# A change to a kernel

A Trainium2 kernel in raw Bass. Each change is traced through the code before it is run; then its result is given, and at the end why.

## The inputs

From the reference program:

~~~python
D_MODEL = 1024
BATCH = 1
SEQ = 512
DEPTH = 2
GRID_W = 64
CTX_LEN = 256
HEAD_DIM = 64
NORM_EPS = 1e-6
POOL_WIDTH = D_MODEL // 4
POOL_WINDOWS = (2, 4, 8, 16)
POOL_GROUP = POOL_WIDTH // 4
GLA_WIDTH = D_MODEL // 4
GLA_DK = 64
GLA_DV = 64
GLA_HEADS = GLA_WIDTH // GLA_DV
GLA_GATE_RANK = 16
GLA_GATE_NORM = 16.0
GLA_CHUNK = 64
ATTN_WIDTH = D_MODEL // 2
ATTN_Q_HEADS = ATTN_WIDTH // HEAD_DIM
ATTN_KV_HEADS = ATTN_Q_HEADS // 4
ATTN_KV_WIDTH = ATTN_KV_HEADS * HEAD_DIM
Q_BLOCK = 128
ROPE_THETA = 10000.0
MLP_HIDDEN = 4 * D_MODEL
IN_SIZES = (POOL_WIDTH,
            GLA_HEADS * GLA_DK, GLA_HEADS * GLA_DK,
            GLA_WIDTH, GLA_WIDTH,
            GLA_GATE_RANK, GLA_GATE_RANK,
            ATTN_WIDTH, ATTN_KV_WIDTH, ATTN_KV_WIDTH)
IN_WIDTH = sum(IN_SIZES)
MIX_WIDTH = POOL_WIDTH + GLA_WIDTH + ATTN_WIDTH
DEPTH_2 = 1
SSM_EXPAND = 2
SSM_D_INNER = SSM_EXPAND * D_MODEL
SSM_HEAD_DIM = 64
SSM_N_HEADS = SSM_D_INNER // SSM_HEAD_DIM
CONV_K = 4
def setup_inputs(seed=0):
    out = dict(first_inputs(seed))
    for name, value in second_inputs(seed + 1).items():
        if name != "x":
            out[name + "_2"] = value
    return out
def setup_inputs(seed=0):
    import zlib
    import numpy as np
    out = dict(_drawn_inputs(seed))
    spreads = {}
    factors = {'b_gate': 3.379,
     'g_gla': 3.49,
     'g_q': 8.0,
     'g_k': 8.0,
     'norm_mix_post_2': 2.725,
     'ssm_D_2': 7.011}
    for name, (base, spread) in spreads.items():
        noise = np.random.default_rng([zlib.crc32(name.encode()), seed]).standard_normal(out[name].shape)
        drawn = base * np.exp(spread * noise) if base else spread * noise
        out[name] = __import__('jax').numpy.asarray(drawn.astype(out[name].dtype))
    for name, factor in factors.items():
        out[name] = (out[name] * factor).astype(out[name].dtype)
    return out
~~~

## The kernel

This version passes the check below. Parts that the changes do not touch are left out, as marked.

~~~python
from contextlib import ExitStack
import numpy as np
import concourse.bass as bass
from concourse import mybir
P = 128
D = 1024
KT = D // P
HALF = 512
CTX_TILES, LAT_TILES = 2, 4
TILES = CTX_TILES + LAT_TILES
CTX = CTX_TILES * P
LAT = LAT_TILES * P
TOK = TILES * P
HEADS_Q, HEADS_KV, HD = 8, 2, 64
# ... lines 15 to 24 left out
AX = mybir.AxisListType.X
# ... lines 26 to 28 left out
        self.core, self.nc, self.name = core, core.nc, name
# ... lines 30 to 38 left out
    def sb(self, what, shape, dt=F32):
        return self.held.enter_context(self.nc.sbuf_tensor(f"{self.name}_{what}", shape, dt))
# ... lines 41 to 48 left out
        self.core.spent = self.sems
# ... lines 50 to 89 left out
        self.before = 0
# ... lines 91 to 102 left out
    def first(self, sp, n, before=0):
# ... lines 104 to 176 left out
    def sb(name, shape, dt=F32):
        return ctx.enter_context(nc.sbuf_tensor(name, shape, dt))
    c.ps = ctx.enter_context(nc.psum_tensor("banks", [P, 8, HALF], F32))
# ... lines 180 to 183 left out
    c.after = c.const[:, 3 * P:4 * P]
    c.ones = c.const[:, 4 * P:5 * P]
    c.ring.ones = c.ones
# ... lines 187 to 189 left out
    c.eps = c.const[:, 20 * P:20 * P + 1]
    c.eps_k = c.const[:, 20 * P + 1:20 * P + 2]
    c.xl = sb("xl", [P, KT, LAT])
    c.xc = sb("xc", [P, KT, CTX])
    c.sums = sb("sums", [P, TOK + LAT])
# ... lines 195 to 227 left out
    def slab(self, pe, i, u, m, before=0):
# ... lines 229 to 240 left out
    def columns(self, pe, g, before=0):
# ... lines 242 to 251 left out
    def cols_out(self, dve, g, at, before=0):
# ... lines 253 to 263 left out
def modulation_start(c, name, a):
    nc, ring = c.nc, c.ring
    with Stage(c, name) as st:
# ... lines 267 to 269 left out
        sq = st.sb("sq", [P, 4, TOK])
        x_loads, turned, placed, squared, added, cleared = (st.sem(x) for x in ("x_loads", "turned", "placed", "squared", "added", "cleared"))
        with st.block() as block:
# ... lines 273 to 295 left out
            def _(act):
                ring.round_first(act, 0)
                for u in range(16):
                    ring.round_next(act, 0, u)
                    k = u - 4
                    if 0 <= k < KT:
# ... lines 302 to 305 left out
                        flat = c.ps[:, b:b + 2, :].rearrange("p b f -> p (b f)")[:, 0:TOK]
# ... lines 307 to 350 left out
            *(st.sem(x) for x in ("sums", "root_ready", "rec_ready", "diag_ready", "spread")))
def at_of(t):
    return (t - CTX_TILES if t >= CTX_TILES else t + LAT_TILES) * P
def norm_apply(c, name, n, first):
    nc = c.nc
    tiles = list(range(first, TILES))
    both = first == 0
    with Stage(c, name) as st:
        root, rec, diag, sums, root_ready, rec_ready, diag_ready, spread = row_roots(c, name, st)
# ... lines 360 to 363 left out
        with st.block() as block:
# ... lines 365 to 385 left out
            def _(dve):
# ... lines 387 to 391 left out
                def scale(k):
# ... lines 393 to 413 left out
def final_norm_apply(c, name):
# ... lines 415 to 417 left out
    with Stage(c, name) as st:
        root, rec, diag, sums, root_ready, rec_ready, diag_ready, spread = row_roots(c, name, st)
# ... lines 420 to 425 left out
        with st.block() as block:
# ... lines 427 to 446 left out
            def _(dve):
# ... lines 448 to 464 left out
                def scale(k):
# ... lines 466 to 504 left out
def projection(c, name, l, a, step):
    nc, ring = c.nc, c.ring
    tiles = list(range(TILES))
    with Stage(c, name) as st:
# ... lines 509 to 514 left out
        with st.block() as block:
# ... lines 516 to 550 left out
            def _(act):
                ring.round_first(act, 0)
                for u in range(16 * step):
                    piece = u // step
                    if u % step == 0 and piece < 4:
                        ring.wait_used(act, 0, u)
                        nc.scalar.activation(c.gqk[:, piece, CTX:], c.ps[:, 2 * (piece % 3), :], ACT.Copy,
                                             scale=HD ** -0.5 if piece < 2 else 1.0).then_inc(qk_read, 1)
# ... lines 559 to 641 left out
def gla(c, name, l, a, first):
    nc = c.nc
    C = TILES
    s0 = first * P
    nb = C - first
    with Stage(c, name) as st:
        sb, sem = st.sb, st.sem
# ... lines 649 to 661 left out
        S = r3[:, 0:5 * 512].rearrange("p (c d f) -> p c d f", c=5, d=4)
        o = r2[:, 0:C * 256].rearrange("p (t h e) -> p t h e", t=C, h=4)
        gg = r2[:, C * 256:].rearrange("p (t h e) -> p t h e", t=C, h=4)
        sq = r1[:, 0:C * 256]
# ... lines 666 to 674 left out
        o_full, o_read, o_sq, o_root, gated = (sem(x) for x in ("o_full", "o_read", "o_sq", "o_root", "gated"))
# ... lines 676 to 678 left out
        with st.block() as block:
# ... lines 680 to 747 left out
            def _(act):
# ... lines 749 to 764 left out
                for t in range(C):
                    for dp in range(4):
                        col = t * P + last_col[dp // 2]
                        last = nc.scalar.activation(kd[:, dp, t * P:(t + 1) * P], bT[:, dp, t * P:(t + 1) * P], ACT.Exp,
                                                    scale=-1.0, bias=bT[:, dp, col:col + 1])
# ... lines 770 to 895 left out
def attention(c, name, l, a, update_ctx):
# ... lines 897 to 899 left out
    C = TILES
    units = [(h, t) for t in range(first, C) for h in range(HEADS_Q)]
    with Stage(c, name) as st:
        sb, sem = st.sb, st.sem
        sq = sb("sq", [P, C, nqk * HD])
        stat = sb("stat", [P, 3, C * nqk])
# ... lines 906 to 913 left out
        loads, squared, root, step, qk_ready, turned, placed = (sem(x) for x in
# ... lines 915 to 1085 left out
        last = product3(nc, c.ps[:, b, :], w[:, k * P:(k + 1) * P], x[:, k, lat], k == 0, k == KT - 1)
# ... lines 1087 to 1090 left out
def out_product(c, name, first, step):
    nc, ring = c.nc, c.ring
    both = first == 0
    n = TOK if both else LAT
    with Stage(c, name) as st:
        ring.fourth_pair(st)
        sq = st.sb("sq", [P, 2, TOK])
        read, squared, added, cleared = (st.sem(x) for x in ("read", "squared", "added", "cleared"))
        mods = Modulation(c, st)
        with st.block() as block:
# ... lines 1101 to 1130 left out
            def _(dve):
                def add(j):
                    dve.wait_ge(squared, j + 2)
                    dve.wait_ge(added, j + 1)
                    nc.vector.tensor_tensor(c.acc[:, 0:n], c.acc[:, 0:n], sq[:, j % 2, 0:n], ALU.add).then_inc(added, 1)
# ... lines 1136 to 1157 left out
def post_product(c, name, y):
    nc, ring = c.nc, c.ring
    with Stage(c, name) as st:
        ring.fourth_pair(st)
        sq = st.sb("sq", [P, 2, LAT])
        placed, squared, added, cleared = (st.sem(x) for x in ("placed", "squared", "added", "cleared"))
        with st.block() as block:
# ... lines 1165 to 1175 left out
            def _(act):
                ring.round_first(act, 0)
                for j in range(8):
# ... lines 1179 to 1182 left out
                    nc.scalar.activation(sq[:, j % 2, :], c.ps[:, j % 4, :], ACT.Square).then_inc(squared, 1)
                    nc.scalar.activation(y[:, j, :], c.ps[:, j % 4, :], ACT.Copy).then_inc(placed, 1)
# ... lines 1185 to 1189 left out
            def _(dve):
                nc.vector.memset(c.acc, 0.0).then_inc(cleared, 1)
                dve.wait_ge(cleared, 2)
                for j in range(8):
                    dve.wait_ge(squared, j + 2)
                    dve.wait_ge(added, j + 1)
                    nc.vector.tensor_tensor(c.acc[:, 0:LAT], c.acc[:, 0:LAT], sq[:, j % 2, :], ALU.add).then_inc(added, 1)
                dve.wait_ge(added, 9)
    ring.close()
def post_residual(c, name, m, y, post, out=None):
    nc = c.nc
    s = slice(CTX_TILES, TILES)
    with Stage(c, name) as st:
        root, rec, diag, sums, root_ready, rec_ready, diag_ready, spread = row_roots(c, name, st)
        gate = st.sb("gate", [P, KT])
        grown, moved = st.sem("grown"), st.sem("moved")
        if out is None:
            sq = st.sb("sq", [P, 2, LAT])
# ... lines 1208 to 1211 left out
        with st.block() as block:
            @block.tensor
            def _(pe):
                for t in range(CTX_TILES, TILES):
                    last = nc.tensor.matmul(c.ps[:, 0, t:t + 1], c.acc[:, at_of(t):at_of(t) + P], c.ones[:, 0:1], start=True, stop=True)
                last.then_inc(sums, 1)
                pe.wait_ge(diag_ready, 2)
                nc.tensor.matmul(c.ps[:, 2, :], c.ones, diag[:, s, :].rearrange("p t f -> p (t f)"), start=True, stop=True).then_inc(spread, 1)
# ... lines 1220 to 1228 left out
            def _(act):
                act.wait_ge(sums, 2)
                nc.scalar.activation(root[:, s], c.ps[:, 0, s], ACT.Sqrt, bias=c.eps, scale=1.0 / D).then_inc(root_ready, 1)
                for k in range(KT):
                    if out is None:
# ... lines 1234 to 1236 left out
                        nc.scalar.activation(sq[:, k % 2, :], c.xl[:, k, :], ACT.Square).then_inc(squared, 1)
                    else:
                        act.wait_ge(turned, k + 2)
                        nc.scalar.activation(rows[:, k // 4, :, (k % 4) * P:(k % 4 + 1) * P],
                                             c.ps[:, 4 + k % 4, :].rearrange("p (t f) -> p t f", t=LAT_TILES), ACT.Copy).then_inc(placed, 1)
# ... lines 1242 to 1250 left out
            def _(dve):
                nc.vector.tensor_tensor(gate[:], c.mod[:, m, :, 0], post, ALU.mult)
                dve.wait_ge(root_ready, 2)
                nc.vector.reciprocal(rec[:, s], root[:, s]).then_inc(rec_ready, 1)
                dve.wait_ge(rec_ready, 2)
                nc.vector.tensor_tensor(diag[:, s, :], c.ident.unsqueeze(1).to_broadcast([P, LAT_TILES, P]),
                                        rec[:, s].unsqueeze(2).to_broadcast([P, LAT_TILES, P]), ALU.mult).then_inc(diag_ready, 1)
# ... lines 1258 to 1261 left out
                for k in range(KT):
# ... lines 1263 to 1266 left out
                    if out is None and k:
                        dve.wait_ge(squared, k + 1)
                        dve.wait_ge(added, k)
                        nc.vector.tensor_tensor(c.acc[:, 0:LAT], c.acc[:, 0:LAT], sq[:, (k - 1) % 2, :], ALU.add).then_inc(added, 1)
                dve.wait_ge(moved, KT + 1)
                if out is None:
                    dve.wait_ge(squared, KT + 1)
                    dve.wait_ge(added, KT)
                    nc.vector.tensor_tensor(c.acc[:, 0:LAT], c.acc[:, 0:LAT], sq[:, (KT - 1) % 2, :], ALU.add).then_inc(added, 1)
                    dve.wait_ge(added, KT + 1)
def mlp(c, name, first, with_mods=False, final=False, y=None):
    nc, ring = c.nc, c.ring
    both = first == 0
# ... lines 1280 to 1283 left out
    with Stage(c, name) as st:
# ... lines 1285 to 1287 left out
        sq = st.sb("sq", [P, 2, n])
# ... lines 1289 to 1296 left out
        with st.block() as block:
# ... lines 1298 to 1328 left out
            def _(act):
                def one_pass(i, last_pass):
# ... lines 1331 to 1343 left out
                    for u in range(8, 8 + 8 * step):
                        ring.round_next(act, i, u)
                        if last_pass and (u - 8) % step == step - 1:
# ... lines 1347 to 1355 left out
                            if final:
                                last = nc.scalar.activation(tmp[:, j % 2, :], c.xl[:, j, :], ACT.Square,
                                                            scale=c.cols[:, COLS["g_final"][0] + j:COLS["g_final"][0] + j + 1])
# ... lines 1359 to 1366 left out
            def _(dve):
                def add(j):
# ... lines 1369 to 1372 left out
                    nc.vector.tensor_tensor(c.acc[:, 0:n], c.acc[:, 0:n], sq[:, j % 2, :], ALU.add).then_inc(added, 1)
                def one_pass(i, last_pass):
                    for u in range(8):
                        dve.wait_ge(rel, i * 8 + u + 2)
                        nc.vector.tensor_tensor(sq[:, u % 2, :], tmp[:, u % 2, :], tmp[:, u % 2, :], ALU.mult).then_inc(squared, 1)
                        dve.wait_ge(squared, i * 8 + u + 2)
                        dve.wait_ge(hid_rounded, i * 8 + u + 2)
                        nc.vector.tensor_tensor(hid.lo[:, u, :], sq[:, u % 2, :], hid.hi[:, u, :].bitcast(F32), ALU.subtract).then_inc(hid_ready, 1)
# ... lines 1381 to 1404 left out
                nc.vector.memset(sq[:, 0, 0:2], 0.0).then_inc(cleared, 1)
# ... lines 1406 to 1414 left out
def first_layer(c, a, l, update_ctx):
    first = 0 if update_ctx else CTX_TILES
    nc = c.nc
    bias = c.small(l, "b_mod")
# ... lines 1419 to 1449 left out
R_LOG, R_IN, R_OUT, R_LAST, R_STEP, R_STEP_OUT, R_SKIP = range(7)
SSM_H, GDN_H = 32, 16
NH = SSM_H + GDN_H
def rates(c, name, a):
    nc = c.nc
    T4 = LAT_TILES
    with Stage(c, name) as st:
        sb, sem = st.sb, st.sem
        ws = sb("ws", [P, KT, 64])
        bias = sb("bias", [P, NH])
# ... lines 1460 to 1467 left out
        R = c.rates
        with st.block() as block:
            @block.sync
            def _(sp):
                sp.dma_start(ws[:], a["w_rates"]).then_inc(loads, 16)
                sp.dma_start(bias[:, 0:SSM_H], a["ssm_dt_bias_2"].to_broadcast([P, SSM_H])).then_inc(loads, 16)
                sp.dma_start(bias[:, SSM_H:], a["gdn_dt_bias_2"].to_broadcast([P, GDN_H])).then_inc(loads, 16)
# ... lines 1475 to 1492 left out
            def _(act):
                act.wait_ge(full, 2)
                nc.scalar.activation(raw[:], c.ps[:, 0, 0:T4 * 64].rearrange("p (t n) -> p t n", t=T4), ACT.Copy).then_inc(taken, 1)
# ... lines 1496 to 1498 left out
                nc.scalar.activation(e[:], raw[:, :, 32:48], ACT.Exp, scale=-1.0).then_inc(taken, 1)
# ... lines 1500 to 1502 left out
                nc.scalar.activation(v[:], v[:], ACT.Exp, scale=-1.0).then_inc(soft, 1)
                act.wait_ge(soft, 3)
                nc.scalar.activation(v[:], v[:], ACT.Ln, bias=1.0).then_inc(soft, 1)
# ... lines 1506 to 1509 left out
            def _(dve):
# ... lines 1511 to 1513 left out
                nc.vector.tensor_tensor(u[:, :, SSM_H:], raw[:, :, 48:64], bias[:, SSM_H:].unsqueeze(1).to_broadcast([P, T4, GDN_H]), ALU.add).then_inc(summed, 1)
# ... lines 1515 to 1525 left out
def scan_products(c, pe, i, u, took):
    nc, ring = c.nc, c.ring
    if not (isinstance(i, int) and i == 0 and u < 2):
        pe.wait_ge(took, i * 6 + u)
    w, freed = ring.slab(pe, i, u)
    for k in range(KT):
        last = product3(nc, c.ps[:, 6 + u % 2, :], w[:, k * P:(k + 1) * P], c.hT[:, k, :], k == 0, k == KT - 1)
    last.then_inc(freed, 1)
def z_products(c, pe, i, n0, n1, took, z_full):
# ... lines 1535 to 1537 left out
    for n in range(n0, n1):
# ... lines 1539 to 1541 left out
        if n % 16 == 0:
            pe.wait_ge(took, i * 6 + 3 + n // 16 + 1)
        at = (t % 2) * 256
        last = product3(nc, c.ps[:, 6 + t // 2, at:at + 256], c.hT[:, k, t * P:(t + 1) * P],
                        ring.pair(4 + k // 4)[:, (k % 4) * 256:(k % 4 + 1) * 256], k == 0, k == KT - 1)
        if n == 15:
            last.then_inc(z_full, 1)
        elif n in (27, 31):
            last.then_inc(ring.freed, 1)
def scan_takes(c, act, i, u, took, z_full, conv_done, gated, xin, zs):
    nc, ring = c.nc, c.ring
    later = not (isinstance(i, int) and i == 0)
    if u < 4:
        ring.wait_used(act, i, u)
        if later:
            act.wait_ge(conv_done, i * 4 + u - 2)
        nc.scalar.activation(xin[:, u, 3:], c.ps[:, 6 + u % 2, :], ACT.Copy).then_inc(took, 1)
        return
    if u == 4:
        act.wait_ge(z_full, i + 2)
        if later:
            act.wait_ge(gated, i + 1)
    else:
        ring.wait_used(act, i, 5)
    nc.scalar.activation(zs[:, 2 * (u - 4):2 * (u - 4) + 2, :], c.ps[:, 2 + u, :].rearrange("p (t f) -> p t f", t=2), ACT.Silu).then_inc(took, 1)
def convolve(c, dve, link, g, xin, acc, par, took, sil_ready, conv_done):
    nc = c.nc
    for j in range(4):
        dve.wait_ge(took, g * 6 + j + 2)
        if j >= 2 or not (isinstance(g, int) and g == 0):
            dve.wait_ge(sil_ready, (g * 4 + max(j - 1, 0) if j >= 1 else g * 4) + 1)
        link(nc.vector.tensor_scalar(acc[:, j % 2, :], xin[:, j, 0:LAT], par[:, 4 * j:4 * j + 1], None, ALU.mult))
        for tap in range(1, 4):
# ... lines 1575 to 1578 left out
            else:
                ins.then_inc(conv_done, 1)
# ... lines 1581 to 1598 left out
def ssm(c, name, a, ysT):
    nc, ring = c.nc, c.ring
    T4, PER = LAT_TILES, 26
    with Stage(c, name) as st:
        sb, sem = st.sb, st.sem
# ... lines 1604 to 1606 left out
        tab = sb("tab", [P, 7, T4, 4])
        sil = c.xc[:].rearrange("p k n -> p (k n)").rearrange("p (j f) -> p j f", j=4)
# ... lines 1609 to 1614 left out
        S = sb("S", [P, 4, 256])
        sq = sb("sq", [P, 256])
        stat = sb("stat", [P, 3, T4])
# ... lines 1618 to 1625 left out
        with st.block() as block:
# ... lines 1627 to 1630 left out
            def _(pe):
# ... lines 1632 to 1635 left out
                def scan(g, part, i):
                    if part == 1:
                        pe.wait_ge(am_ready, g + 2)
                        pe.wait_ge(placed, g * 2 + 1)
                        for ch in range(T4):
                            nc.tensor.matmul(c.ps[:, ch, :], c.after, am[:, ch].rearrange("p h f -> p (h f)"), start=True, stop=True).then_inc(dec_full, 1)
                        pe.wait_ge(sil_ready, g * 4 + 3)
# ... lines 1643 to 1647 left out
                    if part == 2:
                        pe.wait_ge(sil_ready, g * 4 + 5)
                        pe.wait_ge(dec_ready, g * 4 + 3)
                        for ch in range(T4):
                            last = nc.tensor.transpose(c.ps[:, 0, ch * P:(ch + 1) * P], sil[:, 2, ch * P:(ch + 1) * P], c.ident)
                        last.then_inc(b_turned, 1)
                        for ch in range(T4):
                            last = nc.tensor.matmul(c.ps[:, 1, ch * P:(ch + 1) * P], sil[:, 2, ch * P:(ch + 1) * P],
                                                    sil[:, 3, ch * P:(ch + 1) * P], start=True, stop=True)
                        last.then_inc(cb_full, 1)
                    if part == 3:
# ... lines 1659 to 1665 left out
                        pe.wait_ge(dec_ready, g * 4 + 5)
# ... lines 1667 to 1673 left out
                    if part == 4:
                        for ch in range(1, T4):
                            z(i, 4 * ch, 4 * ch + 4)
                            pe.wait_ge(s_ready, g * 3 + ch + 1)
                            nc.tensor.matmul(half(4, ch), sil[:, 3, ch * P:(ch + 1) * P], S[:, ch, :], start=True, stop=True).then_inc(yo_full, 1)
# ... lines 1679 to 1700 left out
            def _(act):
                def takes(i, u):
                    scan_takes(c, act, i, u, took, z_full, conv_done, gated, xin, zs)
                def scan(g, part):
                    if part == 0:
                        act.wait_ge(yt_full, g * 2 + 1)
                        for j in range(4):
                            act.wait_ge(conv_done, g * 4 + j + 2)
                            nc.scalar.activation(sil[:, j, :], acc[:, j % 2, :], ACT.Silu, bias=par[:, 16 + j:17 + j]).then_inc(sil_ready, 1)
                    if part == 1:
                        for ch in range(T4):
                            act.wait_ge(dec_full, g * 4 + ch + 2)
                            nc.scalar.activation(dec[:, ch].rearrange("p h f -> p (h f)"), c.ps[:, ch, :], ACT.Exp).then_inc(dec_ready, 1)
                    if part == 2:
                        act.wait_ge(b_turned, g + 2)
                        nc.scalar.activation(btok[:].rearrange("p t f -> p (t f)"), c.ps[:, 0, :], ACT.Copy).then_inc(btok_ready, 1)
                    if part == 4:
                        for ch in range(T4):
# ... lines 1719 to 1721 left out
                            nc.scalar.activation(sq[:], y[:, ch, :], ACT.Square, accum_out=stat[:, 0, ch:ch + 1]).then_inc(y_sq, 1)
                        act.wait_ge(y_sq, g * 4 + 5)
                        nc.scalar.activation(stat[:, 1, :], stat[:, 0, :], ACT.Sqrt, bias=c.eps, scale=1.0 / 256).then_inc(root, 1)
                    if part == 5:
                        for j in range(2):
                            act.wait_ge(yt_full, g * 2 + j + 2)
                            nc.scalar.activation(ysT[:, bass.ds(g * 2 + j, 1), :].rearrange("p a f -> p (a f)"), c.ps[:, j, :], ACT.Copy,
                                                 scale=c.small(0, "ssm_norm_w_2")[:, bass.ds(g * 2 + j, 1)]).then_inc(placed, 1)
# ... lines 1730 to 1737 left out
            def _(dve):
# ... lines 1739 to 1741 left out
                with dve.Fori(0, GROUPS) as g:
                    link.iteration(g, PER)
                    dve.wait_ge(sil_ready, g * 4 + 1)
                    nc.vector.tensor_copy(par[:], c.small(0, "ssm_par")[:, bass.ds(g * 20, 20)])
                    link(nc.vector.tensor_copy(tab[:].rearrange("p a t h -> p (a t) h"),
                                               c.rates[:].rearrange("p a t h -> p (a t) h")[:, :, bass.ds(g * 4, 4)]))
                    convolve(c, dve, link, g, xin, acc, par, took, sil_ready, conv_done)
                    for ch in range(T4):
                        last = nc.vector.tensor_tensor(am[:, ch], c.upto.unsqueeze(1).to_broadcast([P, 4, P]),
                                                       tab[:, R_LOG, ch, :].unsqueeze(2).to_broadcast([P, 4, P]), ALU.mult)
                    last.then_inc(am_ready, 1)
                    for b in range(2):
                        dve.wait_ge(xs_turned, g * 2 + b + 2)
                        src = c.ps[:, 4 + b, :].rearrange("p (n e) -> p n e", e=64)
                        for out, k in ((xdt, R_STEP), (xw, R_STEP_OUT), (xd, R_SKIP)):
                            f = tab[:, k].rearrange("p t h -> p (t h)")[:, 8 * b:8 * b + 8].unsqueeze(2).to_broadcast([P, 8, 64])
# ... lines 1758 to 1762 left out
                    for ch in range(T4):
                        dve.wait_ge(dec_ready, g * 4 + ch + 2)
# ... lines 1765 to 1767 left out
                    for ch in (1, 2):
                        dve.wait_ge(s_ready, g * 3 + ch + 1)
                        link(nc.vector.tensor_tensor(S[:, ch + 1, :].rearrange("p (h e) -> p h e", h=4), S[:, ch, :].rearrange("p (h e) -> p h e", h=4),
                                                     tab[:, R_LAST, ch, :].unsqueeze(2).to_broadcast([P, 4, 64]), ALU.mult))
                        nc.vector.tensor_tensor(S[:, ch + 1, :], S[:, ch + 1, :], half(0, ch), ALU.add).then_inc(s_ready, 1)
                    for ch in range(T4):
                        dve.wait_ge(y_full, g * 2 + ch // 2 + 2)
                        link(nc.vector.tensor_tensor(y[:, ch, :], half(2, ch), xd[:, ch, :], ALU.add))
                        if ch:
                            dve.wait_ge(yo_full, (g * 3 + (1 if ch == 1 else 3)) + 1)
                            link(nc.vector.tensor_tensor(xd[:, ch, :].rearrange("p (h e) -> p h e", h=4), half(4, ch).rearrange("p (h e) -> p h e", h=4),
                                                         tab[:, R_IN, ch, :].unsqueeze(2).to_broadcast([P, 4, 64]), ALU.mult))
                            link(nc.vector.tensor_tensor(y[:, ch, :], y[:, ch, :], xd[:, ch, :], ALU.add))
                        if ch == 0:
                            dve.wait_ge(took, g * 6 + 7)
# ... lines 1783 to 1785 left out
                    nc.vector.reciprocal(stat[:, 2, :], stat[:, 1, :]).then_inc(gated, 1)
                    dve.wait_ge(gated, g + 2)
                    for ch in range(T4):
                        last = nc.vector.tensor_scalar(y[:, ch, :], y[:, ch, :], stat[:, 2, ch:ch + 1], None, ALU.mult)
                    last.then_inc(yn_ready, 1)
                link.leave_loop(GROUPS, PER)
# ... lines 1792 to 1798 stand in the diff
        acc = c.sums[:, 0:2 * LAT].rearrange("p (j f) -> p j f", j=2)
        par = sb("par", [P, 16])
        tab = sb("tab", [P, 7, T4, 2])
        sil = c.xc[:].rearrange("p k n -> p (k n)").rearrange("p (j f) -> p j f", j=4)
        vtok, zs = (sb(x, [P, T4, 256]) for x in ("vtok", "zs"))
        dec = sb("dec", [P, T4, 2, P])
        ktok = sb("ktok", [P, T4, P])
        am, o_sq_, o, Y, att = (sb(x, [P, T4, 2, P]) for x in ("am", "o_sq_", "o", "Y", "att"))
        own = sb("own", [P, LEVELS, 64])
# ... lines 1808 to 1814 stand in the diff
        U, Uo = halves(o, 0), halves(o, 1)
        S = sb("S", [P, 2, 256])
        R_, vn, vw = (sb(x, [P, 256]) for x in ("R", "vn", "vw"))
# ... lines 1818 to 1828 stand in the diff
            return x.rearrange("p (h f) -> p h f", h=2)
        steps = [0, 2, 3, 4, 6, 7, 8, 10, 11, 12, 14, 15, 16]
        def chunk(ch):
            return slice(ch * P, (ch + 1) * P)
        def prob(hf):
            return [(2 * hf + e // 2, e % 2) for e in range(4)]
        lo_, hi_ = slice(0, 64), slice(64, P)
# ... lines 1836 to 1839 left out
        with st.block() as block:
# ... lines 1841 to 1844 left out
            def _(pe):
                def products(i, u):
                    scan_products(c, pe, i, u, took)
                def z(i, n0, n1):
                    z_products(c, pe, i, n0, n1, took, z_full)
                def level(g, lev):
                    top = lev == LEVELS - 1
                    for hf in range(2):
                        if not top:
                            pe.wait_ge(um_ready, g * 6 + lev + 2)
# ... lines 1855 to 1863 left out
                        last.then_inc(w_full, 1)
                    if lev:
                        for hf in range(2):
                            pe.wait_ge(w_ready, (g * 6 + lev - 1) * 2 + hf + 2)
# ... lines 1868 to 1874 left out
                                    last = nc.tensor.matmul(c.ps[lo_, 3 * hf + 2, e * 64:(e + 1) * 64], W[hi_, ch, h, :], Y[hi_, ch, h, 64:], start=True, stop=True)
                                    continue
                                for q in (lo_, hi_):
                                    last = nc.tensor.matmul(c.ps[q, 3 * hf + 2, e * 64:(e + 1) * 64], W[q, ch, h, :], Z[q, ch, h, :], start=True, stop=True)
                            last.then_inc(xy_full, 1)
                def scan(g, part, i):
                    if part == 0:
# ... lines 1882 to 1888 stand in the diff
                                             start=True, stop=True).then_inc(dec_full, 1)
                    if part == 1:
                        pe.wait_ge(sil_ready, g * 4 + 5)
                        pe.wait_ge(qk_root, g * 2 + 3)
                        for b in range(2):
                            for ch in (2 * b, 2 * b + 1):
# ... lines 1895 to 1901 stand in the diff
                        for ch in range(T4):
                            last = nc.tensor.matmul(c.ps[:, 5, chunk(ch)], sil[:, 1, chunk(ch)], sil[:, 1, chunk(ch)], start=True, stop=True)
                        last.then_inc(kk_full, 1)
                        pe.wait_ge(dec_ready, g * 2 + 2)
                        for ch in range(T4):
                            last = nc.tensor.matmul(c.ps[:, 2, chunk(ch)], sil[:, 1, chunk(ch)], sil[:, 0, chunk(ch)], start=True, stop=True)
                        last.then_inc(kq_full, 1)
                    if part == 2:
                        pe.wait_ge(vtok_ready, g * 2 + 3)
                        pe.wait_ge(ktok_ready, g + 2)
                        pe.wait_ge(dec_ready, g * 2 + 3)
# ... lines 1913 to 1918 left out
                    if part == 4:
                        for ch in range(T4):
                            z(i, *steps[3 * ch:3 * ch + 2])
                            if ch:
                                pe.wait_ge(s_ready, g * 3 + ch + 1)
                                nc.tensor.matmul(c.ps[:, 0, 0:256], sil[:, 1, chunk(ch)], S[:, ch % 2, :], start=True, stop=True).then_inc(ks_full, 1)
                                if ch > 1:
                                    pe.wait_ge(o_ready, g * 4 + ch + 1)
                                nc.tensor.matmul(c.ps[:, 3, 0:256], sil[:, 0, chunk(ch)], S[:, ch % 2, :], start=True, stop=True)
# ... lines 1928 to 1943 left out
                    if part == 5:
                        z(i, 16, 32)
                        pe.wait_ge(yn_ready, g + 2)
                        for j in range(2):
                            for ch in range(T4):
                                last = nc.tensor.transpose(c.ps[:, j, chunk(ch)], o_rows[:, ch, j * P:(j + 1) * P], c.ident)
# ... lines 1950 to 1965 left out
            def _(act):
                def takes(i, u):
                    scan_takes(c, act, i, u, took, z_full, conv_done, gated, xin, zs)
                def level(g, lev):
                    if lev:
                        for hf in range(2):
                            act.wait_ge(w_full, (g * 7 + lev) * 2 + hf + 2)
                            q = hi_ if lev == LEVELS - 1 else slice(0, P)
                            nc.scalar.activation(pairs(W, hf, q), bank(3 * hf, q), ACT.Copy).then_inc(w_ready, 1)
                def scan(g, part):
                    if part == 0:
                        act.wait_ge(yt_full, g * 2 + 1)
                        for j in range(4):
                            act.wait_ge(conv_done, g * 4 + j + 2)
                            nc.scalar.activation(sil[:, j, :], acc[:, j % 2, :], ACT.Silu).then_inc(sil_ready, 1)
                            if j < 2:
                                act.wait_ge(sil_ready, g * 4 + j + 2)
# ... lines 1983 to 1989 stand in the diff
                            nc.scalar.activation(dec[:, 2 * b:2 * b + 2].rearrange("p t h f -> p (t h f)"), c.ps[:, 2 + b, :], ACT.Exp).then_inc(dec_ready, 1)
# ... lines 1991 to 1997 stand in the diff
                        for lev in range(3):
                            level(g, lev)
                    if part == 3:
                        for lev in range(3, LEVELS):
                            level(g, lev)
                    if part == 4:
                        act.wait_ge(o_ready, g * 4 + 5)
                        act.wait_ge(w_ready, g * 12 + 13)
                        nc.scalar.activation(flat(o_sq_), flat(o), ACT.Square).then_inc(o_sq, 1)
                        act.wait_ge(gated, g + 2)
                        nc.scalar.activation(stat[:, 1, :], stat[:, 0, :], ACT.Sqrt, bias=c.eps, scale=1.0 / P).then_inc(root, 1)
                    if part == 5:
                        for j in range(2):
                            act.wait_ge(yt_full, g * 2 + j + 2)
                            nc.scalar.activation(ogT[:, bass.ds(g * 2 + j, 1), :].rearrange("p a f -> p (a f)"), c.ps[:, j, :], ACT.Copy,
                                                 scale=c.small(0, "gdn_norm_w_2")).then_inc(placed, 1)
# ... lines 2014 to 2016 left out
            def _(pool):
# ... lines 2018 to 2020 left out
                def masks(g, levels):
                    for lev in levels:
                        if lev == 1:
                            pool.wait_ge(um_ready, g * 6 + 2)
                        pool.wait_ge(w_full, (g * 7 + lev) * 2 + 1)
                        nc.gpsimd.tensor_tensor(Um.rearrange("p t h f -> p (t h) f"), U.rearrange("p t h f -> p (t h) f"),
                                                mask_64[:, lev, :].unsqueeze(1).to_broadcast([P, 8, 64]), ALU.mult).then_inc(um_ready, 1)
# ... lines 2028 to 2036 left out
            def _(dve):
# ... lines 2038 to 2044 left out
                with dve.Fori(0, GROUPS) as g:
                    link.iteration(g, PER)
                    nc.vector.tensor_copy(par[:], c.small(0, "gdn_par")[:, bass.ds(g * 16, 16)])
                    link(nc.vector.tensor_copy(tab[:].rearrange("p a t h -> p (a t) h"),
                                               c.rates[:].rearrange("p a t h -> p (a t) h")[:, :, bass.ds(g * 2 + SSM_H, 2)]))
                    convolve(c, dve, link, g, xin, acc, par, took, sil_ready, conv_done)
                    for ch in range(T4):
# ... lines 2052 to 2062 stand in the diff
                        last = nc.vector.tensor_tensor(dec[:, ch], dec[:, ch], c.upto.unsqueeze(1).to_broadcast([P, 2, P]), ALU.mult)
                    link(last)
                    dve.wait_ge(kk_full, g + 2)
                    kk = c.ps[:, 5, :].rearrange("p (t f) -> p t f", t=T4)
                    for M, q, cols in ((U, lo_, lo_), (U, hi_, hi_), (Uo, lo_, hi_)):
                        last = nc.vector.tensor_tensor(M[q], dec[q, :, :, cols], kk[q, :, cols].unsqueeze(2).to_broadcast([64, T4, 2, 64]), ALU.mult)
                    link(last)
                    for M, q, n in ((U, slice(0, P), P), (Uo, lo_, 64)):
                        last = nc.vector.tensor_tensor(M[q].rearrange("p t h f -> p (t h) f"), M[q].rearrange("p t h f -> p (t h) f"),
                                                       tab[q, R_STEP].rearrange("p t h -> p (t h)").unsqueeze(2).to_broadcast([n, 8, 64]), ALU.mult)
# ... lines 2073 to 2075 left out
                    nc.vector.tensor_tensor(Z.rearrange("p t h f -> p (t h) f"), ident_64.unsqueeze(1).to_broadcast([P, 8, 64]),
                                            Um.rearrange("p t h f -> p (t h) f"), ALU.subtract).then_inc(um_ready, 1)
                    dve.wait_ge(kq_full, g + 2)
                    for ch in range(T4):
                        last = nc.vector.tensor_tensor(att[:, ch], dec[:, ch], c.ps[:, 2, chunk(ch)].unsqueeze(1).to_broadcast([P, 2, P]), ALU.mult)
                    link(last)
                    every = slice(0, P)
                    for lev in range(LEVELS):
                        for hf in range(2):
                            if lev == 0:
                                dve.wait_ge(w_full, g * 14 + hf + 2)
# ... lines 2087 to 2099 left out
                    tb = lambda k, ch: tab[:, k, ch, :].unsqueeze(2).to_broadcast([P, 2, P])
                    for ch in range(T4):
                        if ch:
                            dve.wait_ge(ks_full, g * 3 + ch + 1)
                            link(nc.vector.tensor_tensor(split(R_[:]), split(c.ps[:, 0, 0:256]), tb(R_IN, ch), ALU.mult))
                            nc.vector.tensor_tensor(R_[:], vtok[:, ch, :], R_[:], ALU.subtract).then_inc(r_ready, 1)
                        else:
                            nc.vector.tensor_copy(R_[:], vtok[:, 0, :]).then_inc(r_ready, 1)
                        dve.wait_ge(vn_full, g * 4 + ch + 2)
                        nc.vector.tensor_tensor(split(vn[:]), split(c.ps[:, 1, 0:256]), tb(R_STEP, ch), ALU.mult)
                        nc.vector.tensor_tensor(split(vw[:]), split(c.ps[:, 1, 0:256]), tb(R_STEP_OUT, ch), ALU.mult).then_inc(vn_ready, 1)
# ... lines 2111 to 2114 left out
                            link(nc.vector.tensor_tensor(split(S[:, (ch + 1) % 2, :]), split(S[:, ch % 2, :]), tb(R_LAST, ch), ALU.mult))
                            dve.wait_ge(p_full, g * 3 + ch + 2)
                            nc.vector.tensor_tensor(S[:, (ch + 1) % 2, :], S[:, (ch + 1) % 2, :], c.ps[:, 2, 0:256], ALU.add).then_inc(s_ready, 1)
                        dve.wait_ge(o_full, g * 4 + ch + 2)
                        if ch:
                            link(nc.vector.tensor_tensor(split(o_rows[:, ch, :]), split(c.ps[:, 3, 0:256]), tb(R_IN, ch), ALU.mult))
                            nc.vector.tensor_tensor(o_rows[:, ch, :], o_rows[:, ch, :], c.ps[:, 4, 0:256], ALU.add).then_inc(o_ready, 1)
# ... lines 2122 to 2133 stand in the diff
    c.ring.close()
def merge(c, name, src, mT, first_branch):
    nc, ring = c.nc, c.ring
    with Stage(c, name) as st:
        ring.fourth_pair(st)
        spare = c.xc[:].rearrange("p k n -> p (k n)").rearrange("p (j f) -> p j f", j=4)
        more = st.sb("sg", [P, 4, LAT])
        m = c.sums[:, 0:2 * LAT].rearrange("p (j f) -> p j f", j=2)
# ... lines 2142 to 2145 left out
        with st.block() as block:
# ... lines 2147 to 2169 left out
            def _(act):
                ring.round_first(act, 0)
                for u in range(24):
                    if u < 8:
                        nc.scalar.activation(half.hi[:, u, :], src[:, u, :], ACT.Copy).then_inc(rounded, 1)
# ... lines 2175 to 2177 left out
                    if u == 15:
                        ring.wait_used(act, 0, 15)
                        for k in range(KT):
                            nc.scalar.activation(half.hi[:, k, :], src[:, KT + k, :], ACT.Copy).then_inc(rounded, 1)
# ... lines 2182 to 2203 left out
def split_merged(c, name, mT):
    nc = c.nc
    with Stage(c, name) as st:
        rounded, split = st.sem("rounded"), st.sem("split")
        with st.block() as block:
            @block.scalar
            def _(act):
                for k in range(KT):
                    nc.scalar.activation(c.mix.hi[:, k, :], mT[:, k, :], ACT.Copy).then_inc(rounded, 1)
# ... lines 2213 to 2218 left out
def second_block(c, a, out):
# ... lines 2220 to 2224 left out
    with ExitStack() as held:
# ... lines 2226 to 2228 left out
        c.rates = held.enter_context(nc.sbuf_tensor("rates", [P, 7, LAT_TILES, NH], F32))
# ... lines 2230 to 2246 left out
COLS = {}
# ... lines 2248 to 2277 left out
def _constants():
# ... lines 2279 to 2282 left out
    eps = np.zeros((P, 2), np.float32)
# ... lines 2284 to 2303 left out
def _layout(i):
# ... lines 2305 to 2321 left out
    bias = _columns(i["ssm_conv_b_2"])
# ... lines 2323 to 2369 left out
~~~

## The check

Each version is built for the chip and then run in the instruction-level simulator with its race detector on. The run must end, and the outputs must be finite and agree with the reference within bounds. A version can fail by a data race, a semaphore race, a deadlock, NaN or inf, wrong values, a read of memory that it has not written, or a refusal by the build. The simulator fills memory that was never written with NaN and refuses most reads of bytes that still belong to an earlier tile. The race detector takes semaphore waits and drains, with what follows from them, as order. Queue order serves between TensorE's matmuls and transposes, except in the row-tile case below; on another engine it does not order a compute instruction's write after an earlier compute instruction's read, whatever the distance. It also counts as data races, when nothing orders them, two engines on one PSUM bank and 32-partition quadrant, reads included; two matmuls from different row tiles of one tiling mode into one bank and quadrant; and two Pool instructions in which different Q7 cores both read or both write the same 16 partitions, the cores being counted from each operand's start partition. A wait on an engine's compute instruction covers its earlier compute instructions. Most reads of SBUF or PSUM bytes last written under another tensor's name are refused, padding included.

## Change 1, to the kernel above

~~~diff
--- before.py
+++ after.py
@@ -1792,7 +1792,7 @@
     c.ring.close()
 def gdn(c, name, a, ogT):
     nc, ring = c.nc, c.ring
-    T4, PER = LAT_TILES, 29
+    T4, PER = LAT_TILES, 32
     with Stage(c, name) as st:
         sb, sem = st.sb, st.sem
         xin = sb("xin", [P, 4, LAT + 3])
@@ -1808,7 +1808,7 @@
         mask_64, ident_64 = own[:, 0:LEVELS - 1], own[:, LEVELS - 1]
         flat = lambda x: x[:].rearrange("p t h f -> p (t h f)")
         halves = lambda x, n: flat(x)[:, 512 * n:512 * n + 512].rearrange("p (t h f) -> p t h f", t=T4, h=2)
-        rn = flat(o_sq_).rearrange("p (a f) -> p a f", a=2)
+        roots, scales = sb("roots", [P, 2, T4]), sb("scales", [P, 2, 2, T4])
         sq = flat(o).rearrange("p (a f) -> p a f", a=2)
         Um, Z = halves(am, 0), halves(am, 1)
         W, X = halves(o_sq_, 0), halves(o_sq_, 1)
@@ -1818,11 +1818,11 @@
         o_rows = o[:].rearrange("p t h f -> p t (h f)")
         stat = sb("stat", [P, 3, T4 * 2])
         names = ("took", "z_full", "conv_done", "gated", "sil_ready", "am_ready", "dec_full", "dec_ready", "qk_sq", "sums", "qk_root",
-                 "qk_ready", "k_turned", "v_turned", "kk_full", "kq_full", "ktok_ready", "vtok_ready", "um_ready", "w_full", "w_ready",
+                 "k_turned", "v_turned", "kk_full", "kq_full", "ktok_ready", "vtok_ready", "um_ready", "w_full", "w_ready",
                  "xy_full", "xy_ready", "ks_full", "r_ready", "vn_full", "vn_ready", "p_full", "s_ready", "o_full", "o_ready",
                  "o_sq", "root", "yn_ready", "yt_full", "placed", "step", "zeroed")
         sems = {x: sem(x) for x in names}
-        (took, z_full, conv_done, gated, sil_ready, am_ready, dec_full, dec_ready, qk_sq, sums, qk_root, qk_ready, k_turned, v_turned,
+        (took, z_full, conv_done, gated, sil_ready, am_ready, dec_full, dec_ready, qk_sq, sums, qk_root, k_turned, v_turned,
          kk_full, kq_full, ktok_ready, vtok_ready, um_ready, w_full, w_ready, xy_full, xy_ready, ks_full, r_ready, vn_full, vn_ready,
          p_full, s_ready, o_full, o_ready, o_sq, root, yn_ready, yt_full, placed, step, zeroed) = (sems[x] for x in names)
         def split(x):
@@ -1882,7 +1882,9 @@
                         pe.wait_ge(placed, g * 2 + 1)
                         for j in range(2):
                             pe.wait_ge(qk_sq, g * 2 + j + 2)
-                            nc.tensor.matmul(c.ps[:, j, :], c.ones, sq[:, j, :], start=True, stop=True).then_inc(sums, 1)
+                            for ch in range(T4):
+                                last = nc.tensor.matmul(c.ps[:, 0, T4 * j + ch:T4 * j + ch + 1], sq[:, j, chunk(ch)], c.ones[:, 0:1], start=True, stop=True)
+                            last.then_inc(sums, 1)
                         pe.wait_ge(am_ready, g + 2)
                         for b in range(2):
                             nc.tensor.matmul(c.ps[:, 2 + b, :], c.after, am[:, 2 * b:2 * b + 2].rearrange("p t h f -> p (t h f)"),
@@ -1895,7 +1897,6 @@
                                 for j in range(2):
                                     last = nc.tensor.transpose(c.ps[:, b, (ch % 2) * 256 + j * P:(ch % 2) * 256 + (j + 1) * P], sil[:, 2 + j, chunk(ch)], c.ident)
                             last.then_inc(v_turned, 1)
-                        pe.wait_ge(qk_ready, g + 2)
                         for ch in range(T4):
                             last = nc.tensor.transpose(c.ps[:, 4, chunk(ch)], sil[:, 1, chunk(ch)], c.ident)
                         last.then_inc(k_turned, 1)
@@ -1983,7 +1984,7 @@
                                 nc.scalar.activation(sq[:, j, :], sil[:, j, :], ACT.Square).then_inc(qk_sq, 1)
                         for j in range(2):
                             act.wait_ge(sums, g * 2 + j + 2)
-                            nc.scalar.activation(rn[:, j, :], c.ps[:, j, :], ACT.Sqrt, bias=c.eps if j else c.eps_k,
+                            nc.scalar.activation(roots[:, j, :], c.ps[:, 0, T4 * j:T4 * j + T4], ACT.Sqrt, bias=c.eps if j else c.eps_k,
                                                  scale=1.0 if j else float(P)).then_inc(qk_root, 1)
                         for b in range(2):
                             act.wait_ge(dec_full, g * 2 + b + 2)
@@ -1991,7 +1992,9 @@
                     if part == 1:
                         for b in range(2):
                             act.wait_ge(v_turned, g * 2 + b + 2)
-                            nc.scalar.activation(vtok[:, 2 * b:2 * b + 2, :], c.ps[:, b, :].rearrange("p (t f) -> p t f", t=2), ACT.Copy).then_inc(vtok_ready, 1)
+                            for ch in (2 * b, 2 * b + 1):
+                                last = nc.scalar.activation(vtok[:, ch, :], c.ps[:, b, (ch % 2) * 256:(ch % 2) * 256 + 256], ACT.Copy, scale=roots[:, 1, ch:ch + 1])
+                            last.then_inc(vtok_ready, 1)
                         act.wait_ge(k_turned, g + 2)
                         nc.scalar.activation(ktok[:].rearrange("p t f -> p (t f)"), c.ps[:, 4, :], ACT.Copy).then_inc(ktok_ready, 1)
                     if part == 2:
@@ -2052,11 +2055,12 @@
                         last = nc.vector.tensor_tensor(am[:, ch], c.upto.unsqueeze(1).to_broadcast([P, 2, P]),
                                                        tab[:, R_LOG, ch, :].unsqueeze(2).to_broadcast([P, 2, P]), ALU.mult)
                     last.then_inc(am_ready, 1)
-                    for j in range(2):
-                        dve.wait_ge(qk_root, g * 2 + j + 2)
-                        link(nc.vector.reciprocal(rn[:, j, :], rn[:, j, :]))
-                        last = nc.vector.tensor_tensor(sil[:, j, :], sil[:, j, :], rn[:, j, :], ALU.mult)
-                    last.then_inc(qk_ready, 1)
+                    dve.wait_ge(qk_root, g * 2 + 3)
+                    link(nc.vector.reciprocal(scales[:, 0], roots[:]))
+                    link(nc.vector.tensor_tensor(scales[:, 1], scales[:, 0], scales[:, 0], ALU.mult))
+                    for k in (R_STEP, R_STEP_OUT):
+                        last = nc.vector.tensor_tensor(tab[:, k], tab[:, k], scales[:, 1, 1].unsqueeze(2).to_broadcast([P, T4, 2]), ALU.mult)
+                    link(last)
                     for ch in range(T4):
                         if ch % 2 == 0:
                             dve.wait_ge(dec_ready, g * 2 + ch // 2 + 2)
@@ -2122,12 +2126,16 @@
                         else:
                             nc.vector.tensor_copy(o_rows[:, 0, :], c.ps[:, 4, 0:256]).then_inc(o_ready, 1)
                     dve.wait_ge(o_sq, g + 2)
-                    nc.vector.tensor_reduce(stat[:, 0, :], o_sq_[:].rearrange("p t h f -> p (t h) f"), AX, ALU.add)
+                    link(nc.vector.tensor_reduce(stat[:, 0, :], o_sq_[:].rearrange("p t h f -> p (t h) f"), AX, ALU.add))
+                    of_q = lambda n: scales[:, n, 0].unsqueeze(2).to_broadcast([P, T4, 2])
+                    by_token = lambda n: stat[:, n].rearrange("p (t h) -> p t h", h=2)
+                    nc.vector.tensor_tensor(by_token(0), by_token(0), of_q(1), ALU.mult)
                     dve.wait_ge(took, g * 6 + 7)
                     nc.vector.tensor_tensor(o_rows, o_rows, zs[:], ALU.mult).then_inc(gated, 1)
                     dve.wait_ge(gated, g + 2)
                     dve.wait_ge(root, g + 2)
                     link(nc.vector.reciprocal(stat[:, 2, :], stat[:, 1, :]))
+                    link(nc.vector.tensor_tensor(by_token(2), by_token(2), of_q(0), ALU.mult))
                     nc.vector.tensor_tensor(o[:].rearrange("p t h f -> p (t h) f"), o[:].rearrange("p t h f -> p (t h) f"),
                                             stat[:, 2, :].unsqueeze(2).to_broadcast([P, 8, P]), ALU.mult).then_inc(yn_ready, 1)
                 link.leave_loop(GROUPS, PER)
~~~

### Trace

1. The diff, hunk by hunk.
- `PER` in `gdn` goes from 29 to 32.
- `rn`, an alias of `o_sq_`, is replaced by new buffers `roots` [P,2,4] and `scales` [P,2,2,4].
- `qk_ready` leaves both name lists.
- PE part 0: the sums go from one 512-column matmul per `j` in bank `j` to four one-column matmuls per `j`, all in bank 0, columns 4j to 4j+3.
- PE part 1: `pe.wait_ge(qk_ready, g + 2)` goes.
- ACT part 0: Sqrt reads bank 0, columns 4j to 4j+3, into `roots`.
- ACT part 1: `vtok` is copied per chunk with scale `roots[:, 1, ch]`.
- DVE: the normalising of `sil` goes; `scales` is formed, and `tab` rows `R_STEP` and `R_STEP_OUT` are scaled.
- DVE tail: `stat` is scaled by the q factors.

2. `PER`. The removed loop held one `link(reciprocal)` for each of two `j`: minus 2. Its replacement has three links (reciprocal, square, `link(last)`). The tail gains `link(tensor_reduce)` and the second `link` on `by_token(2)`. The net is -2 + 3 + 2 = 3, and 29 + 3 = 32. The constant agrees.

3. New buffers and shapes. `roots` takes 32 bytes and `scales` 64 bytes per partition, so space hardly moves. `scales[:, 0]` is [P,2,4], matching `roots[:]`. `scales[:, 1, 1]` is [P,4], broadcast to [P,4,2] against `tab[:, k]`, also [P,4,2]. In the sums, `sq[:, j, chunk(ch)]` is stationary [128 channels,128 tokens] and `c.ones[:, 0:1]` is moving, so the output is [128 tokens,1]. Each is a complete product; a later start that clears bank bits does not change data already written.

4. Algebra. With k left unnormalised and root r, the state update wants w/r. The equation becomes w'_i = (beta_i/r_i²)(r_i v_i - k_i S - sum k_i k_j w'_j). `vtok` carries r_i v_i, and `tab[:, R_STEP]` and `R_STEP_OUT` carry 1/r². `U` is also multiplied by the scaled `R_STEP`, by the partition's token. For q, the output is linear in q: the square sum is multiplied by 1/rq² before the eps Sqrt, and the reciprocal by 1/rq afterwards. The values match the old form.

5. The sums, first trip g = 0. PE does:
`pe.wait_ge(qk_sq, 2)`, four matmuls into `c.ps[:, 0, 0..3]`, `sums` rises to its second value; then `pe.wait_ge(qk_sq, 3)`, four matmuls into `c.ps[:, 0, 4..7]`, `sums` rises again.
ACT does Silu 0, Square 0, Silu 1, Square 1, Silu 2, Silu 3, then `act.wait_ge(sums, 2)` and the Sqrt reading `c.ps[:, 0, 0:4]`, then `act.wait_ge(sums, 3)` and the Sqrt reading columns 4 to 7.

Does anything order the PE's `j = 1` matmuls and the ACT's `j = 0` Sqrt? Both touch bank 0 on all four quadrants. The Sqrt's wait asks for `sums` 2, which the `j = 0` group alone meets. PE's wait for the second group is on `qk_sq` 3, signalled by Square 1, which ACT issues before the Sqrt. Neither covers the other access.

6. Is there an indirect order? ACT's Silu 2 and 3 wait on `conv_done`, from DVE's `convolve`. That function waits on `took` and `sil_ready`, neither of which comes from the sums matmuls. PE next waits on `am_ready` after the group, and meets `qk_root` only in part 1, `pe.wait_ge(qk_root, g * 2 + 3)`, after both groups. The lines between the Squares and the Sqrt loop are all visible and hold no other wait. Thus nothing orders them.

The old code put `j = 0` in bank 0 and `j = 1` in bank 1, so the same waits sufficed there. The Trainium skill's PSUM page says a TensorE write and a ScalarE read on one bank and quadrant collide even at disjoint columns, so separate columns do not help.

7. Middle and last trips. At any g the waits are `sums` at 2g+2 against `qk_sq` at 2g+3: the same pair, still unordered. In practice Silu 2 and 3 delay the Sqrt, so the matmuls may well have finished, but that is timing and not a wait.

8. `qk_ready` removal. It made PE's k transposes follow DVE's rewrite of `sil`; that rewrite is gone, and `sil_ready` 4g+5 plus `qk_root` 2g+3 cover the raw `sil` and the reads of bank 0 before the v transposes overwrite it. This closes.

9. ACT reading `roots` as a scale after writing it. Same-engine order alone would not do. PE raises `v_turned` only after `qk_root` 2g+3, and ACT waits for `v_turned`, so the Sqrt results are complete.

10. DVE neighbours. `roots` is read after `qk_root` 2g+3. Both `tab` products are covered by `link(last)` before `U` uses `R_STEP`. The `by_token(0)` product follows a linked reduce, and ACT's Sqrt waits on `gated` g+2, raised by a later DVE instruction, which covers it. `by_token(2)` follows the linked reciprocal and is linked itself. `W` still shares bytes with `o_sq_`, where `rn` no longer lives, so that alias only loses a user.

11. Weighing. Counts, shapes, algebra and the other waits hold. The one fault is bank 0: the second sums group on PE against the first Sqrt on ACT, unordered in every group from g = 0. The forecast is a data race as a PSUM bank conflict, met before any wrong value would be seen.

Verdict before the run: it fails with a data race (chance of passing: 10 in 100).

### Result

The version failed with a data race.

~~~text
PsumBankConflict: PSUM bank conflict (core 0): Activation READ(banks) and the earlier PE WRITE(banks) both use PSUM bank 0, partitions 0-31, and nothing orders them: the earlier instruction is PE instruction #11951 and engine Activation is only synchronized with PE instructions through #11947.
Prior Instruction I-16710 :  PE Matmult out=[dt.float32@banks_set+7:[[4096, 128], [1, 1]]] in=[dt.float32@const_set+512:[[2562, 128], [1, 1]], dt.float32@gdn_o_set+896:[[1024, 128], [1, 128]]] start_tensor_calc=True stop_tensor_calc=True tile_size=(128, 128) tile_position=(0, 0)  update:S[gdn_sums]++1
Current Instruction I-21273 : ACT Activation wait:S[gdn_sums]>=R[Activation_tmp_21270] out=[dt.float32@gdn_roots_set:[[8, 128], [1, 4]]] in=[dt.float32@banks_set:[[4096, 128], [1, 4]], dt.float32@const_set+2561:[[2562, 128], [1, 1]], 128, 0] func=ActivationFunctionType.Sqrt  update:S[gdn_qk_root]++1
~~~

## Trying a fix

Steps 5 to 7 found it. The Activation READ is the first Sqrt on `gdn_roots`; the PE WRITE at `banks_set+7` is column 7, last of the `j = 1` group. Both Sqrts must wait for both groups, which `sums` at `g * 2 + 3` supplies while keeping one bank.

~~~diff
--- before.py
+++ after.py
@@ -1984,5 +1984,5 @@
                                 nc.scalar.activation(sq[:, j, :], sil[:, j, :], ACT.Square).then_inc(qk_sq, 1)
                         for j in range(2):
-                            act.wait_ge(sums, g * 2 + j + 2)
+                            act.wait_ge(sums, g * 2 + 3)
                             nc.scalar.activation(roots[:, j, :], c.ps[:, 0, T4 * j:T4 * j + T4], ACT.Sqrt, bias=c.eps if j else c.eps_k,
                                                  scale=1.0 if j else float(P)).then_inc(qk_root, 1)
~~~

Both Sqrts now follow both groups of matmuls, and the v transposes return to bank 0 only after `qk_root` at `g * 2 + 3`. No cycle arises: PE's second group needs only Square 1, which ACT issues earlier. No count or space changes. What remains is a fault that the early stop hid, in the scaled `tab`, the tail or the rounding of unnormalised k, which lowers the odds somewhat. Chance of passing: 85 in 100.

The patched version passed the check.

The run confirms that ordering the first Sqrt after both sums groups removes the conflict, and that no other fault shows; the patched version was not run on a chip. It cures the fault and keeps every line of the change; the wait that it alters is one that the change had left as it was. It gives up any overlap of the first Sqrt with the second group, which only separate banks would allow. For the second Sqrt the threshold was already 3 at g = 0, so nothing changes there.

## Why change 1 failed

The deciding rule is that a TensorE write and a ScalarE read of one bank and 32-partition quadrant need an order between them, whichever columns they use. The message gives it, and the Trainium skill's PSUM page agrees. Before the change, the bank per `j`, not a wait, kept the second sums matmul and the first Sqrt apart.

On a chip, an actual overlap would raise the collision error and could corrupt the read. Silu 2 and 3 delay the Sqrt, so overlap may be rare; not run.

The trace in hindsight. The forecast before the run was right. Step 5 decided it, by setting `sums` 2 against `qk_sq` 3 and noting that both accesses lie in bank 0. Recounted, these hold: `PER` 32, `sums` thresholds 2 and 3, columns 0 to 7. Step 6 ruled out an order through `convolve`, part of which is left out; the message settles that nothing ordered the pair. The patched version keeps `PER`, the removed `qk_ready`, the new scaling and the `roots` reads, so the closings of steps 2 to 4 and 8 to 10 stand in the simulator.

To carry over. When several small PSUM results that had a bank each are packed into one bank, check that every read by another engine is ordered against every write to the same bank and quadrant, and not only against the writes to its own columns. Either side may do the waiting: the reader for the later writes, or the later writes for the reader.
